# A change to a kernel

A Trainium2 kernel in Tile for eight cores. Each change is traced through the code before it is run; then its result is given, and at the end why.

## The inputs

From the reference program:

~~~python
D_MODEL = 1024
BATCH = 1
SEQ = 128
DEPTH = 1
DEC_BATCH = 1
DEC_SEQ = 1024
PAST_LEN = 128
GRID_W = 64
CHUNK = 128
D_G = 1024
G_HEADS = 8
G_DIM = D_G // G_HEADS
D_RNN = 1024
LRU_HEADS = 16
LRU_DIM = D_RNN // LRU_HEADS
CONV_W = 4
CONV_PAD_L = 2
LRU_C = 8.0
D_FF = 4 * D_MODEL
N_MOD = 6
EPS = 1e-6
SPLITS = [D_G, 2 * D_G, 2 * D_G + D_RNN, 2 * D_G + 2 * D_RNN, 2 * D_G + 2 * D_RNN + D_MODEL]
IN_COLS = 2 * D_G + 2 * D_RNN + 2 * D_MODEL
kernel_name = "hybrid_gmlp_rglru_diffusion_step"
_drawn_inputs = setup_float32
def setup_float32(seed: int = 0) -> dict:
    key = jax.random.key(0)
    ks = jax.random.split(key, 32)
    nrm = lambda k, s, sc: jax.random.normal(k, s, jnp.float32) * sc
    p_lam = jax.random.uniform(ks[20], (DEPTH, 2, D_RNN), jnp.float32, 0.9, 0.999)
    return {
        'x_prompt': nrm(ks[0], (BATCH, SEQ, D_MODEL), 1.0),
        'x_sample': nrm(ks[1], (DEC_BATCH, DEC_SEQ, D_MODEL), 1.0),
        'state_lru': nrm(ks[2], (DEC_BATCH, DEPTH, 2, D_RNN), 0.5),
        'c': nrm(ks[3], (DEC_BATCH, D_MODEL), 1.0),
        'c_ctx': nrm(ks[4], (D_MODEL,), 1.0),
        'w_ada': nrm(ks[5], (DEPTH, D_MODEL, N_MOD * D_MODEL), 0.5 * D_MODEL ** -0.5),
        'b_ada': nrm(ks[6], (DEPTH, N_MOD * D_MODEL), 0.01),
        'g_pre_mix': 1.0 + nrm(ks[7], (DEPTH, D_MODEL), 0.05),
        'g_post_mix': 1.0 + nrm(ks[8], (DEPTH, D_MODEL), 0.05),
        'g_pre_mlp': 1.0 + nrm(ks[9], (DEPTH, D_MODEL), 0.05),
        'g_post_mlp': 1.0 + nrm(ks[10], (DEPTH, D_MODEL), 0.05),
        'w_in': nrm(ks[11], (DEPTH, D_MODEL, IN_COLS), D_MODEL ** -0.5),
        'g_sgu': 1.0 + nrm(ks[12], (DEPTH, D_G), 0.05),
        'w_sp': nrm(ks[13], (DEPTH, G_HEADS, CHUNK, CHUNK), CHUNK ** -0.5),
        'b_sp': 1.0 + nrm(ks[14], (DEPTH, G_HEADS, CHUNK), 0.05),
        'conv_w': nrm(ks[15], (DEPTH, CONV_W, D_RNN), CONV_W ** -0.5),
        'conv_b': nrm(ks[16], (DEPTH, D_RNN), 0.01),
        'w_ra': nrm(ks[17], (DEPTH, 2, LRU_HEADS, LRU_DIM, LRU_DIM), LRU_DIM ** -0.5),
        'b_ra': nrm(ks[18], (DEPTH, 2, D_RNN), 0.1),
        'w_ri': nrm(ks[19], (DEPTH, 2, LRU_HEADS, LRU_DIM, LRU_DIM), LRU_DIM ** -0.5),
        'b_ri': nrm(ks[21], (DEPTH, 2, D_RNN), 0.1),
        'lam': jnp.log(p_lam) - jnp.log1p(-p_lam),
        'w_br_g': nrm(ks[22], (DEPTH, D_G, D_MODEL), D_G ** -0.5),
        'w_br_r': nrm(ks[23], (DEPTH, D_RNN, D_MODEL), D_RNN ** -0.5),
        'w_out': nrm(ks[24], (DEPTH, D_MODEL, D_MODEL), D_MODEL ** -0.5),
        'w_ff1': nrm(ks[25], (DEPTH, D_MODEL, D_FF), D_MODEL ** -0.5),
        'w_ff2': nrm(ks[26], (DEPTH, D_FF, D_MODEL), D_FF ** -0.5),
    }
def setup_float32(seed=0):
    import zlib
    import numpy as np
    out = dict(_drawn_inputs(seed))
    spreads = {}
    factors = {'state_lru': 7.429,
     'g_post_mix': 4.33,
     'g_pre_mlp': 3.628,
     'g_post_mlp': 4.108,
     'g_sgu': 7.947,
     'b_sp': 8.0,
     'b_ra': 2.868}
    for name, (base, spread) in spreads.items():
        noise = np.random.default_rng([zlib.crc32(name.encode()), seed]).standard_normal(out[name].shape)
        drawn = base * np.exp(spread * noise) if base else spread * noise
        out[name] = __import__('jax').numpy.asarray(drawn.astype(out[name].dtype))
    for name, factor in factors.items():
        out[name] = (out[name] * factor).astype(out[name].dtype)
    return out
def setup_inputs():
    return {k: jnp.asarray(v).astype(jnp.bfloat16) for k, v in setup_float32(0).items()}
~~~

## The kernel

This version passes the check below. Parts that the changes do not touch are left out, as marked.

~~~python
from contextlib import ExitStack
from concourse import mybir, bass
from concourse.libnrt import PhysicalAddress, get_dma_mask_from_physical, logical_to_physical_core_id
from concourse.masks import make_identity
BF = mybir.dt.bfloat16
F32 = mybir.dt.float32
AF = mybir.ActivationFunctionType
OP = mybir.AluOpType
ET = mybir.EngineType
AX = ("core_a", "core_b", "hbm")
EPS = 1e-6
def input_shard_spec():
    return {
        "c": (None, AX),
        "c_ctx": (AX,),
        "w_ada": (None, AX, None),
        "state_lru": (None, None, None, AX),
        "g_sgu": (None, AX),
        "w_sp": (None, AX, None, None),
        "b_sp": (None, AX, None),
        "conv_w": (None, None, AX),
        "conv_b": (None, AX),
# ... lines 23 to 30 left out
def kernel(tc, ins, outs):
    nc = tc.nc
    P = 128
    NO = 144
    NH = (64, 80)
    HL = ((0, 64), (64, 144))
    FL = ((0, 88), (88, 144))
    pid = nc.partition_id()
    SYNC = mybir.DependencyInfo(mybir.DependencyClass.Sync, mybir.DependencyReason.DATA)
    xp, xsamp = ins["x_prompt"][0], ins["x_sample"][0]
    out_p, out_s, out_st = outs[0][0], outs[1][0], outs[2][0, 0]
    with ExitStack() as es:
        cst = es.enter_context(tc.sbuf_pool(name="cst", bufs=1))
        big = es.enter_context(tc.sbuf_pool(name="big", bufs=1))
        ps = es.enter_context(tc.psum_pool(name="ps", bufs=1))
        def zbank(dt=F32, name="zb"):
            return ps.tile([P, 512 if dt == F32 else 1024], dt, name=name, tag="z", bufs=6)
        def sbank(shape, dt=F32, name="sbk"):
            return ps.tile(shape, dt, name=name, tag="s", bufs=2)
        sx_all = cst.tile([P, 8, 2], F32, name="sx_all")
        ss_all = cst.tile([P, 8, 9], F32, name="ss_all")
        ag_all = cst.tile([P, 8, 2, NO], BF, name="ag_all")
        yg_all = cst.tile([P, 8, NO], BF, name="yg_all")
        yr_all = cst.tile([P, 8, NO], BF, name="yr_all")
        h2p = [cst.tile([P, 8, n], BF, name=f"h2p{i}") for i, n in enumerate(NH)]
        fr = [cst.tile([P, 8, hi - lo], BF, name=f"fr{i}") for i, (lo, hi) in enumerate(FL)]
        st_all = cst.tile([2, 8, P], BF, name="st_all")
        tok_all = cst.tile([P, 8, 1], F32, name="tok_all")
        wbr2 = [big.tile([P, 8, 1024], BF, name=f"wb{i}") for i in range(2)]
        wbg, wbr = wbr2
        mod1_all = wbr[:, :, 0:64].bitcast(F32)
        mod2_all = wbr[:, :, 64:192].bitcast(F32)
# ... lines 63 to 66 left out
        sems = list(cc.sems)
        es.enter_context(tc.manual_schedule(engines={ET.PE, ET.Activation, ET.DVE, ET.Pool, ET.SP}))
        def allgather(dst, src, sem, pat="R p f -> S p R f"):
            inc = cc.remote_dma_broadcast_einops(dst[:], src[:], remote_sem=sem, repeat=pat)
            cc.wait_inc(sem, inc, acquire=[dst[:]])
        def alltoall(dst, src, sem, pat="R p S f -> S p R f"):
            inc = cc.remote_dma_broadcast_einops(dst[:], src[:], remote_sem=sem, rearrange=pat)
            cc.wait_inc(sem, inc, acquire=[dst[:]])
        def arms():
            for arm in tc.SwitchCoreId([ET.Pool], n=128):
                me = arm.logical % 8
                def target(r):
                    pd = logical_to_physical_core_id(arm.logical - me + r, arm.node_id_4 & 1, trn_type="TRN2")
                    pa = PhysicalAddress.from_phys(pd)
                    return dict(pid=pa.pnc, routing_id=pa.rid, dma_engine_mask=get_dma_mask_from_physical(arm.pa.phys, pd))
                yield me, target
        def to_partner(dst, src, sem):
            for me, target in arms():
                cc.remote_dma(dst[:], src, remote_sem=sem, **target(me ^ 1))
            cc.wait_inc(sem, 16, acquire=[dst[:]])
        chain = []
        def bigload(out, in_, depth=3, after=None):
            d = nc.sync.dma_start(out=out, in_=in_)
            if len(chain) >= depth:
                tc.add_manual_dep(d.ins, chain[-depth].ins.name, SYNC, reason="load depth")
            if after is not None:
                tc.add_manual_dep(d.ins, after.ins.name, SYNC, reason="leave the queues to the exchange")
            chain.append(d)
        U, V, XR, GR, GA, GB = range(6)
        rvc = cst.tile([4, P], BF, name="rvc")
        rvb = cst.tile([56, P], BF, name="rvb")
        rv2 = cst.tile([11, P], BF, name="rv2")
        rv3 = cst.tile([24, P], BF, name="rv3", tag="rvb")
# ... lines 100 to 103 left out
        ada1 = [big.tile([P, 1024], BF, name=f"ada1{m}", tag=f"w{6 + m}") for m in range(2)]
# ... lines 105 to 108 left out
        xt = big.tile([P, 9, 1024], BF, name="xt", tag="xt")
        xo_row = big.tile([P, 1024], BF, name="xo_row", tag="th2")
        nc.sync.dma_start(out=xo_row[:], in_=xsamp[bass.ds(pid * 128, 128), :])
        nc.sync.dma_start(out=xt[:, 8], in_=xp)
        XS = xsamp.rearrange("(i p) d -> p i d", p=P)
        wsrc = ins["w_in"][0].rearrange("(k p) n -> p k n", p=P)
        win = [big.tile([P, 8, P], BF, name=f"win{m}", tag=f"w{m}") for m in range(6)]
        def load_w(m):
            bigload(win[m][:], wsrc[:, :, bass.ds(pid * 128 + m * 1024, 128)])
# ... lines 118 to 123 left out
        xo_rowp = big.tile([16, 1024], BF, name="xo_rowp", tag="th3")
        bigload(xo_rowp[:], xp[bass.ds(pid * 16, 16), :])
        load_w(GA)
        ada2 = big.tile([P, 4096], BF, name="ada2", tag="ada2")
        load_w(U)
        for h in range(2):
            bigload(ada2[:, 2048 * h:2048 * h + 2048], wada[:, 2048 + 2048 * h:4096 + 2048 * h])
        load_w(GB)
        load_w(GR)
        for j, nm in enumerate(("g_post_mix", "g_pre_mlp", "g_post_mlp")):
            nc.sync.dma_start(out=rv3[8 * j:8 * j + 8, :], in_=ins[nm][0].rearrange("(k p) -> k p", p=P))
        def load_br(t, nm):
            src = ins[nm][0].rearrange("(k p) n -> p k n", p=P)
            for h in range(4):
                bigload(t[:, 2 * h:2 * h + 2], src[:, 2 * h:2 * h + 2])
        load_br(wbg, "w_br_g")
        wout = [big.tile([P, 1024], BF, name=f"wout{k}", tag=f"w{k}") for k in (6, 7)]
        ident = cst.tile([P, P], BF, name="ident")
        make_identity(nc, ident[:])
        ones = cst.tile([P, P], BF, name="ones")
        nc.vector.memset(ones[:], 1.0)
        mhalf = cst.tile([P, 16], F32, name="mhalf")
        nc.vector.memset(mhalf[:], -0.5)
        epst = cst.tile([P, 1], F32, name="epst")
        nc.vector.memset(epst[:], EPS)
        wblk = cst.tile([P, 4, P], BF, name="wblk")
        nc.vector.memset(wblk[:], 0.0)
        rowt = cst.tile([P, 256], BF, name="rowt")
        nc.vector.memset(rowt[:], 0.0)
        xrb = big.tile([P, 1158], BF, name="xrb", tag="xrb")
# ... lines 154 to 161 left out
        warm = cst.tile([P, 1], F32, name="warm")
        tpc = sbank([P, 4], BF, "tpc")
        nc.tensor.transpose(tpc[:], rvc[:], ident[0:4, 0:4])
        v4 = cst.tile([P, 4], F32, name="v4")
        nc.vector.tensor_copy(v4[:], tpc[:])
        thc = cst.tile([P, 2], F32, name="thc")
        nc.scalar.activation(thc[:], v4[:, 0:2], AF.Tanh, scale=0.5)
        lam = v4[:, 2:4]
        sp = cst.tile([P, 8], F32, name="sp")
        nc.vector.tensor_scalar(sp[:, 0:2], lam, -1.0, None, OP.mult)
        tch = cst.tile([P, 2], F32, name="tch")
        nc.vector.scalar_tensor_tensor(tch[:], thc[:], 1.0, v4[:, 0:2], OP.add, OP.mult)
        nc.vector.tensor_tensor(sp[:, 2:4], lam, sp[:, 0:2], OP.min)
        scT = cst.tile([P, 2], BF, name="scT")
# ... lines 176 to 180 left out
        v1 = cst.tile([P, 56], F32, name="v1")
        nc.vector.tensor_copy(v1[:], tpb[:])
        cs = cst.tile([P, 2], F32, name="cs")
        ncs = cst.tile([P, 2], F32, name="ncs")
        def modpart(w, n, dst):
            for t in range(n):
                nc.tensor.matmul(dst[:, 2 * t:2 * t + 2], lhsT=w(t), rhs=scT[:], start=True, stop=True, skip_group_check=True)
        pm1 = sbank([P, 32], name="pm1")
        modpart(lambda t: ada1[t // 8][:, 128 * (t % 8):128 * (t % 8) + 128], 16, pm1)
        m1p = cst.tile([P, 32], F32, name="m1p", tag="mp")
        nc.vector.tensor_copy(m1p[:], pm1[:])
        allgather(mod1_all, m1p, sems[0])
        ssx = cst.tile([P, 3], F32, name="ssx")
        rsx = cst.tile([P, 9], F32, name="rsx")
        junk = big.tile([P, 2, 1024], BF, name="junk", tag="L5")
# ... lines 196 to 205 left out
        wsp = cst.tile([P, P], BF, name="wsp", tag="wsp")
# ... lines 207 to 209 left out
        xo = big.tile([P, 8, NO], BF, name="xo")
# ... lines 211 to 222 left out
        v2 = cst.tile([P, 35], F32, name="v2")
# ... lines 224 to 226 left out
        hS = big.tile([P, 8, 1152], BF, name="hS", tag="hS")
        xs = [big.tile([P, 2, 1024], BF, name=f"xs{j}", tag=f"L{j}") for j in range(5)]
        def xst(i):
            return xs[i // 2][:, i % 2]
        def scale_x(i, act=False):
            if act:
                nc.scalar.activation(xst(i), xt[:, i], AF.Copy, scale=rsx[:, i:i + 1])
            else:
                nc.vector.tensor_scalar(xst(i), xt[:, i], rsx[:, i:i + 1], None, OP.mult)
        A1 = cst.tile([P, 8, 2], F32, name="A1")
        m1 = cst.tile([P, 16, 2], F32, name="m1", tag="ms")
        def evict(k, lo, hi, c, src, act):
            if act:
                nc.scalar.activation(hS[:, k, lo:hi], src, AF.Identity, scale=A1[:, k, c:c + 1], bias=m1[:, k, c:c + 1])
            else:
                nc.vector.tensor_scalar(hS[:, k, lo:hi], src, A1[:, k, c:c + 1], m1[:, k, c:c + 1], OP.mult, OP.add)
        def modsum(dst, src, o):
            nc.vector.tensor_reduce(dst.rearrange("p n c -> p (n c)"), src.rearrange("p r n -> p n r"), mybir.AxisListType.X, OP.add)
            nc.vector.tensor_tensor(dst, dst, v1[:, o:o + dst.shape[1]].unsqueeze(2).broadcast_to(list(dst.shape)), OP.add)
# ... lines 246 to 255 left out
        def tr_bank(i0, j):
            tp = zbank(BF)
            tpv = tp[:].rearrange("p (k t) -> p k t", k=2)
            for k in range(2):
                for i in range(4):
                    nc.tensor.transpose(tpv[:, k, 128 * i:128 * i + 128], xst(i0 + i)[:, 128 * (2 * j + k):128 * (2 * j + k) + 128], ident[:])
            return tpv
# ... lines 263 to 274 left out
        PIECES = ((0, 512), (512, 1024), (1024, 1152))
        def zpiece(m, lo, hi):
            zp = zbank()
            for k in range(8):
                nc.tensor.matmul(zp[:, 0:hi - lo], lhsT=win[m][:, k, :], rhs=hS[:, k, lo:hi], start=(k == 0), stop=(k == 7))
            return zp
        W = 1155
        xr_ps = {}
        def xr_mm(j):
            xr_ps[j] = zpiece(XR, *PIECES[j])
        def xr_ev(j):
            lo, hi = PIECES[j]
            off = 2 + lo if lo < 1024 else 1029
            nc.scalar.copy(xrb[:, off:off + hi - lo], xr_ps[j][:, 0:hi - lo])
        gv = big.tile([P, 9, P], BF, name="gv", tag="gv")
        gsq = big.tile([P, 9, P], BF, name="gsq", tag="gsq")
        ssv = cst.tile([P, 9], F32, name="ssv")
        v_ps = {}
        def v_mm(c0, c1):
            zp = zbank()
            for c in range(c0, c1):
                for k in range(8):
                    nc.tensor.matmul(zp[:, 128 * (c - c0):128 * (c - c0) + 128], lhsT=hS[:, k, 128 * c:128 * c + 128],
                                     rhs=win[V][:, k, :], start=(k == 0), stop=(k == 7))
            v_ps[c0] = zp
        def v_ev(c0, c1):
            nc.scalar.activation(gv[:, c0:c1], v_ps[c0][:, 0:128 * (c1 - c0)].rearrange("p (c f) -> p c f", f=P), AF.Gelu_apprx_tanh)
# ... lines 302 to 307 left out
        dg = cst.tile([P, 4, P], BF, name="dg")
        for k in range(4):
            nc.vector.tensor_scalar(dg[:, k], ident[:], convw[:, k:k + 1], None, OP.mult)
        hb = cst.tile([P, 4], F32, name="hb")
# ... lines 312 to 317 left out
        xc = big.tile([P, W], BF, name="xc", tag="xc")
        GP = ((0, 512), (512, 1024), (1024, W))
        def conv(j):
            lo, hi = GP[j]
            zp = zbank()
            for k in range(4):
                nc.tensor.matmul(zp[:, 0:hi - lo], lhsT=dg[:, k], rhs=xrb[:, lo + k:hi + k], start=(k == 0), stop=(k == 3))
            nc.vector.tensor_scalar(xc[:, lo:hi], zp[:, 0:hi - lo], convb, None, OP.add)
        th = [big.tile([P, W], F32, name=f"th{g}", tag=f"L{2 + g}") for g in range(2)]
        th += [big.tile([P, W], BF, name=f"th{g}", tag=f"th{g}") for g in (2, 3)]
        def gate(g, j):
            lo, hi = GP[j]
            gp = zbank()
            nc.tensor.matmul(gp[:, 0:hi - lo], lhsT=wblk[:, g, :], rhs=xc[:, lo:hi], start=True, stop=True)
            nc.scalar.activation(th[g][:, lo:hi], gp[:, 0:hi - lo], AF.Tanh, bias=hb[:, g:g + 1], scale=0.5)
# ... lines 333 to 354 left out
        wspT = cst.tile([P, P], BF, name="wspT")
# ... lines 356 to 358 left out
        gbc = cst.tile([P, P], BF, name="gbc", tag="wsp")
# ... lines 360 to 362 left out
        m2p = cst.tile([P, 64], F32, name="m2p", tag="mp")
# ... lines 364 to 366 left out
        vn = big.tile([P, 9, P], BF, name="vn", tag="vn")
        nc.gpsimd.tensor_tensor(vn[:], gv[:], gbc[:].unsqueeze(1).broadcast_to([P, 9, P]), OP.mult)
        nc.vector.tensor_copy(m2p[:], pm2[:])
        allgather(mod2_all, m2p, sems[3])
        for d in range(2):
            nc.vector.scalar_tensor_tensor(th[2 + d][:], th[2 + d][:], 1.0, xc[:], OP.add, OP.mult)
        av = [big.tile([P, W], F32, name=f"av{d}", tag=f"L{d}") for d in range(2)]
        ty = [big.tile([P, W], F32, name=f"ty{d}", tag=f"L{4 + d}") for d in range(2)]
        ag = big.tile([P, 8, 2, NO], BF, name="ag", tag="ag")
        yg = big.tile([P, 8, NO], BF, name="yg", tag="yg")
        yr = big.tile([P, 8, NO], BF, name="yr", tag="yr")
        gu = big.tile([P, 1152], BF, name="gu", tag="gu")
        ggr = big.tile([P, 1152], BF, name="ggr", tag="ggr")
        def slots(t, lo, hi):
            return t[:, lo // 128:hi // 128, 0:128] if lo < 1024 else t[:, :, 128:144]
        def pview(ap, lo):
            return ap.rearrange("p (s t) -> p s t", t=128 if lo < 1024 else 16)
        for d in range(2):
            nc.scalar.activation(ty[d][:], th[d][:], AF.Tanh, bias=cs[:, d:d + 1], scale=cs[:, d:d + 1])
        for d in range(2):
            nc.scalar.activation(av[d][:], th[d][:], AF.Exp, bias=ncs[:, d:d + 1], scale=ncs[:, d:d + 1])
        def decay(d):
            nc.vector.tensor_tensor(th[d][:], av[d][:], av[d][:], OP.mult)
            nc.vector.scalar_tensor_tensor(ty[d][:], th[d][:], 1.0, ty[d][:], OP.add, OP.mult)
        def raw_z(dst, m, idx):
            lo, hi = PIECES[idx]
            zp = zpiece(m, lo, hi)
            if dst is ag:
                nc.vector.tensor_copy(slots(ag[:, :, 0], lo, hi), pview(zp[:, 0:hi - lo], lo))
            else:
                nc.vector.tensor_copy(dst[:, lo:hi], zp[:, 0:hi - lo])
        raw_z(ag, GA, 0)
        raw_z(ag, GA, 1)
        decay(0)
        raw_z(ag, GA, 2)
        decay(1)
        tpv3 = sbank([P, 24], BF, "tpv3")
        nc.tensor.transpose(tpv3[:], rv3[:], ident[0:24, 0:24])
        nc.vector.tensor_copy(v2[:, 0:24], tpv3[:])
        rv = cst.tile([P, 9], F32, name="rv")
        nc.vector.tensor_reduce(rv[:], ss_all[:].rearrange("p r c -> p c r"), mybir.AxisListType.X, OP.add)
        nc.vector.tensor_scalar(rv[:], rv[:], 1.0 / 1024, EPS, OP.mult, OP.add)
        nc.gpsimd.tensor_tensor(rv[:], rv[:], mhalf[:, 0:9], OP.pow)
        M2 = cst.tile([P, 32, 2], F32, name="M2", tag="ms")
        modsum(M2[:], mod2_all, 16)
        load_br(wbr, "w_br_r")
        coef = cst.tile([P, 4, 8, 2], F32, name="coef")
        def vecb(o):
            return v2[:, o:o + 8].unsqueeze(2).broadcast_to([P, 8, 2])
        nc.vector.scalar_tensor_tensor(coef[:, 0], M2[:, 0:8], 0.5, vecb(0), OP.mult, OP.mult)
        nc.vector.tensor_copy(coef[:, 1], M2[:, 8:16])
        nc.vector.scalar_tensor_tensor(coef[:, 2], M2[:, 16:24], 1.0, vecb(8), OP.add, OP.mult)
        nc.vector.tensor_tensor(coef[:, 3], M2[:, 24:32], vecb(16), OP.mult)
        raw_z(gu, U, 0)
        raw_z(gu, U, 1)
        raw_z(gu, U, 2)
        for c in range(9):
            nc.vector.tensor_scalar(vn[:, c], vn[:, c], rv[:, c:c + 1], None, OP.mult)
        for d in range(2):
            nc.scalar.activation(ty[d][:], ty[d][:], AF.Sqrt, scale=0.25)
        def spatial(idx):
            lo, hi = PIECES[idx]
            c0, c1 = lo // 128, hi // 128
            n = c1 - c0
            zp = zbank()
            nc.tensor.matmul(zp[:, 0:128 * n], lhsT=ones[:], rhs=rowt[:, 0:128].unsqueeze(1).broadcast_to([P, n, P]), start=True, stop=False,
                             skip_group_check=True)
            for c in range(c0, c1):
                nc.tensor.matmul(zp[:, 128 * (c - c0):128 * (c - c0) + 128], lhsT=vn[:, c], rhs=wspT[:], start=False, stop=(c == c1 - 1),
                                 skip_group_check=True)
            return zp
        hv = [big.tile([P, W], BF, name=f"hv{d}", tag=f"L{2 + d}") for d in range(2)]
        def scan(d):
            a, b, h, h0 = av[d], ty[d], hv[d], v2[:, 33 + d:34 + d]
            if d == 0:
                nc.vector.tensor_tensor_scan(h[:, 0:1024], a[:, 0:1024], b[:, 0:1024], h0, OP.mult, OP.add)
                nc.vector.tensor_tensor_scan(h[:, 1027:W], a[:, 1027:W], b[:, 1027:W], 0.0, OP.mult, OP.add)
            else:
                nc.vector.tensor_tensor_scan(h[:, 1023::-1], a[:, 1023::-1], b[:, 1023::-1], h0, OP.mult, OP.add)
                nc.vector.tensor_tensor_scan(h[:, W - 1:1026:-1], a[:, W - 1:1026:-1], b[:, W - 1:1026:-1], 0.0, OP.mult, OP.add)
        def drive(d):
            nc.vector.scalar_tensor_tensor(ty[d][:], ty[d][:], 0.5e-6, th[2 + d][:], OP.max, OP.mult)
        drive(0)
        scan(0)
        nc.scalar.activation(gu[:], gu[:], AF.Gelu_apprx_tanh)
        for idx in range(3):
            lo, hi = PIECES[idx]
            zp = zpiece(GB, lo, hi)
            nc.scalar.activation(slots(ag[:, :, 1], lo, hi), pview(zp[:, 0:hi - lo], lo), AF.Tanh, scale=0.5)
        nc.scalar.activation(ag[:, :, 0], ag[:, :, 0], AF.Tanh, scale=0.5)
        sps = [spatial(idx) for idx in range(3)]
        for idx in range(3):
            lo, hi = PIECES[idx]
            nc.vector.tensor_tensor(slots(yg, lo, hi), pview(gu[:, lo:hi], lo), pview(sps[idx][:, 0:hi - lo], lo), OP.mult)
        drive(1)
        alltoall(yg_all, yg, sems[5])
        alltoall(ag_all, ag, sems[4], "R p S j f -> S p R j f")
        for idx in range(3):
            lo, hi = PIECES[idx]
            zp = zpiece(GR, lo, hi)
            nc.scalar.activation(ggr[:, lo:hi], zp[:, 0:hi - lo], AF.Gelu_apprx_tanh)
        nc.scalar.activation(warm[:], epst[:], AF.Sqrt)
        scan(1)
        st2 = cst.tile([P, 2], BF, name="st2")
        nc.vector.tensor_tensor(hv[0][:, 0:1024], hv[0][:, 0:1024], hv[1][:, 0:1024], OP.add)
        nc.vector.tensor_copy(st2[:, 0:1], hv[0][:, W - 1:W])
        nc.vector.tensor_copy(st2[:, 1:2], hv[1][:, 1027:1028])
        nc.vector.tensor_tensor(hv[0][:, 1027:W], hv[0][:, 1027:W], hv[1][:, 1027:W], OP.add)
        for lo, hi in ((0, 1024), (1024, 1152)):
            o = lo if lo == 0 else 1027
            yr_op = nc.vector.tensor_tensor(slots(yr, lo, hi), pview(hv[0][:, o:o + hi - lo], lo), pview(ggr[:, lo:hi], lo), OP.mult)
        alltoall(yr_all, yr, sems[6])
        worder = (6, 7, XR, V, GA, GB, U, GR)
        wout += [big.tile([P, 1024], BF, name=f"wout{k}", tag=f"w{k}") for k in worder[2:]]
        src = ins["w_out"][0].rearrange("(k p) n -> p k n", p=P)
        ff1 = big.tile([P, 8, 2048], BF, name="ff1")
        ff2 = [big.tile([P, 8, 1024], BF, name=f"ff2{h}", tag=("xt", "hS")[h]) for h in range(2)]
        src1 = ins["w_ff1"][0].rearrange("(k p) n -> p k n", p=P)
        src2 = ins["w_ff2"][0].rearrange("(k p) n -> p k n", p=P)
        for k in range(7):
            bigload(wout[k][:], src[:, k])
        bigload(wout[7][:], src[:, 7], after=yr_op)
        for k in range(8):
            bigload(ff1[:, k], src1[:, k])
        for h in range(8):
            bigload(ff2[h // 4][:, 2 * (h % 4):2 * (h % 4) + 2], src2[:, 2 * h:2 * h + 2])
        cx = [big.tile([P, 8, NO], dt, name=f"cx{q}", tag=tg) for q, (dt, tg) in
              enumerate(((F32, "L4"), (F32, "L5"), (F32, "ag"), (BF, "xc")))]
        for q in (0, 2, 1, 3):
            nc.gpsimd.tensor_copy(cx[q][:, :, 0:128], coef[:, q, :, 0:1].broadcast_to([P, 8, 128]))
            nc.gpsimd.tensor_copy(cx[q][:, :, 128:144], coef[:, q, :, 1:2].broadcast_to([P, 8, 16]))
        def full(dt, name, tag):
            return big.tile([P, 8, NO], dt, name=name, tag=tag)
        TB1, TB2 = full(F32, "tb1", "L0"), full(F32, "tb2", "L1")
        X1, TT = full(F32, "x1", "L2"), full(F32, "t", "L3")
        MGT, SQ = full(BF, "mg", "gu"), full(BF, "sq", "gv")
        H2 = [big.tile([P, 8, n], BF, name=f"h2{i}", tag=("vn", "gsq")[i]) for i, n in enumerate(NH)]
        def stage(lhs, rhs, nk, n, m0, m1):
            zp = zbank()
            for m in range(m0, m1):
                for k in range(nk):
                    nc.tensor.matmul(zp[:, (m - m0) * n:(m - m0 + 1) * n], lhsT=lhs(k, m), rhs=rhs(k), start=(k == 0), stop=(k == nk - 1))
            return zp[:, 0:(m1 - m0) * n].rearrange("p (m t) -> p m t", t=n)
        def cols(w):
            return lambda k, m: w[:, k, 128 * m:128 * m + 128]
        MG = (((0, 8),), ((0, 4), (4, 8)))
        def branch(t, w, src, j, i, g):
            (lo, hi), (m0, m1) = HL[i], MG[i][g]
            zv = stage(cols(w), lambda k: src[:, k, lo:hi], 8, hi - lo, m0, m1)
            nc.vector.scalar_tensor_tensor(t[:, m0:m1, lo:hi], ag_all[:, m0:m1, j, lo:hi], 1.0, zv, OP.add, OP.mult)
        def branch_r(i, g):
            (lo, hi), (m0, m1) = HL[i], MG[i][g]
            branch(TB2, wbr, yr_all, 1, i, g)
            nc.vector.tensor_tensor(MGT[:, m0:m1, lo:hi], TB1[:, m0:m1, lo:hi], TB2[:, m0:m1, lo:hi], OP.add)
        def ssum(lo, hi):
            sps = sbank([P, hi - lo], name="ssps")
            for m in range(8):
                nc.tensor.matmul(sps[:], lhsT=ones[:], rhs=SQ[:, m, lo:hi], start=(m == 0), stop=(m == 7))
            return sps
        def rstd(sps, tag):
            n = sps.shape[1]
            r = cst.tile([P, n], F32, name=f"rst{tag}", tag="rst", bufs=2)
            nc.scalar.activation(r[:], sps[:], AF.Sqrt, scale=1.0 / 1024, bias=epst[:])
            nc.vector.reciprocal(r[:], r[:])
            return r[:].unsqueeze(1).broadcast_to([P, 8, n])
        zo = {}
        def outproj(i, g):
            (lo, hi), (m0, m1) = HL[i], MG[i][g]
            zo[i, g] = stage(lambda k, m: wout[k][:, 128 * m:128 * m + 128], lambda k: MGT[:, worder_k(k), lo:hi], 8, hi - lo, m0, m1)
            nc.scalar.activation(SQ[:, m0:m1, lo:hi], zo[i, g], AF.Square, scale=0.5)
        def out_ev(i, g):
            (lo, hi), (m0, m1) = HL[i], MG[i][g]
            nc.vector.tensor_tensor(TT[:, m0:m1, lo:hi], zo[i, g], cx[0][:, m0:m1, lo:hi], OP.mult)
        def worder_k(k):
            return k
        def mid1(i, sps):
            lo, hi = HL[i]
            r = rstd(sps, f"a{i}")
            nc.vector.tensor_tensor(TT[:, :, lo:hi], TT[:, :, lo:hi], r, OP.mult)
            nc.vector.tensor_tensor(X1[:, :, lo:hi], TT[:, :, lo:hi], xo[:, :, lo:hi], OP.add)
            nc.scalar.activation(SQ[:, :, lo:hi], X1[:, :, lo:hi], AF.Square)
            nc.vector.tensor_tensor(TT[:, :, lo:hi], X1[:, :, lo:hi], cx[2][:, :, lo:hi], OP.mult)
        def mid2(i, sps):
            lo, hi = HL[i]
            r = rstd(sps, f"b{i}")
            nc.vector.tensor_tensor(TT[:, :, lo:hi], TT[:, :, lo:hi], r, OP.mult)
            nc.vector.tensor_tensor(H2[i][:], TT[:, :, lo:hi], cx[1][:, :, lo:hi], OP.add)
            to_partner(h2p[i], H2[i][:], sems[7 + i])
        ft2 = big.tile([P, 2, 16, NO], BF, name="ft2", tag="ada2")
        fto, ftp = ft2[:, 0], ft2[:, 1]
        nrl = [0]
        def ff1_group(ft, src, i, m0, m1):
            lo, hi = HL[i]
            n = hi - lo
            zv = stage(cols(ff1), lambda k: src[:, k], 8, n, m0, m1)
            nrl[0] += 1
            rl = big.tile([P, m1 - m0, n], BF, name=f"rl{n}", tag=("rl", "xrb")[nrl[0] % 2])
            nc.scalar.activation(rl[:], zv, AF.Relu)
            nc.vector.tensor_tensor(ft[:, m0:m1, lo:hi], rl[:], rl[:], OP.mult)
# ... lines 566 to 581 left out
        tok = cst.tile([P, 1], F32, name="tok")
# ... lines 583 to 586 left out
        for m0 in (0, 8):
            ff1_group(fto, H2[0], 0, m0, m0 + 8)
        sB2 = ssum(*HL[1])
        mid2(1, sB2)
        for m0 in (0, 8):
            ff1_group(ftp, h2p[0], 0, m0, m0 + 8)
        for m0 in range(0, 16, 4):
            ff1_group(fto, H2[1], 1, m0, m0 + 4)
        x1b = full(BF, "x1b", "yr")
        nc.gpsimd.tensor_copy(x1b[:], X1[:])
        x1row = big.tile([P, 2, 1024], BF, name="x1row", tag="L1")
        tp = zbank(BF)
        for k in range(8):
            nc.tensor.transpose(tp[0:88, 128 * k:128 * k + 128], x1b[:, k, 0:88], ident[:])
        nc.scalar.copy(x1row[0:88, 0], tp[0:88, :])
        tp = zbank(BF)
        for k in range(8):
            o = 64 * (k // 4)
            nc.tensor.transpose(tp[o:o + 64, 128 * (k % 4):128 * (k % 4) + 128], x1b[:, k, 80:144], ident[:])
        nc.scalar.copy(x1row[:, 1, 0:512], tp[:, 0:512])
        tps = sbank([2, P], BF, name="tps")
        nc.tensor.transpose(tps[:], st2[:], ident[:])
        strow = cst.tile([2, P], BF, name="strow")
        nc.vector.tensor_copy(strow[:], tps[:])
        allgather(st_all, strow, sems[11])
        for m0 in range(0, 16, 4):
            ff1_group(ftp, h2p[1], 1, m0, m0 + 4)
        nc.sync.dma_start(out=out_st.rearrange("s (r p) -> s r p", p=P), in_=st_all[:])
        yrow = [big.tile([88, 1024], BF, name="yrow0", tag="th2"), big.tile([128, 512], BF, name="yrow1", tag="th3")]
        for t in yrow:
            nc.gpsimd.tensor_copy(t[:, 0:8], tok_all[0:t.shape[0], :, 0])
        GB2 = full(BF, "gf", "gu")
        fs = [big.tile([P, 8, hi - lo], BF, name=f"fs{i}", tag=("yg", "vn")[i]) for i, (lo, hi) in enumerate(FL)]
        def ff2_mm(ft, j, m0, m1, extra=None):
            lo, hi = FL[j]
            n = hi - lo
            zp = zbank()
            for m in range(m0, m1):
                o = zp[:, (m - m0) * n:(m - m0 + 1) * n]
                for k in range(16):
                    nc.tensor.matmul(o, lhsT=ff2[k // 8][:, k % 8, 128 * m:128 * m + 128], rhs=ft[:, k, lo:hi],
                                     start=(k == 0), stop=(k == 15 and extra is None))
                if extra is not None:
                    nc.tensor.matmul(o, lhsT=ident[:], rhs=extra[:, m], start=False, stop=True)
            return zp[:, 0:(m1 - m0) * n].rearrange("p (m t) -> p m t", t=n)
        def partner_mm(j, m0, m1):
            nc.scalar.copy(fs[j][:, m0:m1], ff2_mm(ftp, j, m0, m1))
            if m1 == 8:
                to_partner(fr[j], fs[j][:], sems[9 + j])
        def own_mm(j, m0, m1):
            lo, hi = FL[j]
            zv = ff2_mm(fto, j, m0, m1, fr[j])
            nc.scalar.activation(SQ[:, m0:m1, lo:hi], zv, AF.Square)
            nc.vector.tensor_tensor(GB2[:, m0:m1, lo:hi], zv, cx[3][:, m0:m1, lo:hi], OP.mult)
        def own_pe(j, ps2, m0, m1):
            lo, hi = ((0, 88), (80, 144))[j]
            n = hi - lo
            sps, tp = ps2
            for o in ((0,), (0, 64))[j]:
                for m in range(m0, m1):
                    nc.tensor.matmul(sps[o:o + n, :], lhsT=SQ[:, m, lo:hi], rhs=ones[:, 0:1], start=(m == 0), stop=(m == 7),
                                     skip_group_check=True)
            for k in range(m0, m1):
                o, c = (0, k) if j == 0 else (64 * (k // 4), k % 4)
                nc.tensor.transpose(tp[o:o + n, 128 * c:128 * c + 128], GB2[:, k, lo:hi], ident[:])
        def own_rows(j, ps2):
            np_ = (88, 128)[j]
            sps, tp = ps2
            w = (1024, 512)[j]
            r = cst.tile([P, 1], F32, name=f"rr{j}")
            nc.scalar.activation(r[0:np_, :], sps[0:np_, :], AF.Sqrt, scale=1.0 / 1024, bias=epst[0:np_, :])
            nc.vector.reciprocal(r[0:np_, :], r[0:np_, :])
            nc.vector.scalar_tensor_tensor(yrow[j][:], tp[0:np_, 0:w], r[0:np_, :], x1row[0:np_, j, 0:w], OP.mult, OP.add)
            dst = ydst[j]
            for me, target in arms():
                if me:
                    cc.remote_dma(dst[:, me], yrow[j][:], remote_sem=sems[13 + j], **target(0))
                else:
                    inc = sum(target(r)["dma_engine_mask"].bit_count() for r in range(1, 8))
                    cc.wait_inc(sems[13 + j], inc, acquire=[dst])
        ydst = [wbr2[0][0:88], wbr2[1][:, :, 0:512]]
        OS = out_s.rearrange("(r t) d -> t r d", t=128)
        OPR = out_p.rearrange("(r t) d -> t r d", t=16)
        t0 = sbank([P, 1], name="ssr"), None
        partner_mm(0, 0, 4)
        partner_mm(0, 4, 8)
        own_mm(0, 0, 4)
        own_mm(0, 4, 8)
        partner_mm(1, 0, 4)
        t0 = t0[0], zbank(BF)
        own_pe(0, t0, 0, 8)
        partner_mm(1, 4, 8)
        own_rows(0, t0)
        nc.scalar.dma_start(out=OS[0:88, 0], in_=yrow[0][:])
        nc.sync.dma_start(out=OS[0:88, 1:8], in_=ydst[0][:, 1:8])
        t1 = sbank([P, 1], name="ssr1"), zbank(BF)
        own_mm(1, 0, 4)
        own_mm(1, 4, 8)
        own_pe(1, t1, 0, 4)
        own_pe(1, t1, 4, 8)
        own_rows(1, t1)
        for h in range(2):
            c = slice(512 * h, 512 * h + 512)
            (nc.scalar, nc.sync)[h].dma_start(out=OS[88:128, 1:8, c], in_=ydst[1][64 * h + 8:64 * h + 48, 1:8])
            (nc.scalar, nc.sync)[h].dma_start(out=OPR[:, 1:8, c], in_=ydst[1][64 * h + 48:64 * h + 64, 1:8])
            (nc.scalar, nc.sync)[h].dma_start(out=OS[88:128, 0, c], in_=yrow[1][64 * h + 8:64 * h + 48])
            (nc.scalar, nc.sync)[h].dma_start(out=OPR[:, 0, c], in_=yrow[1][64 * h + 48:64 * h + 64])
~~~

## The check

Each version is built for the chip and then run in the instruction-level simulator with its race detector on. The run must end, and the outputs must be finite and agree with the reference within bounds. A version can fail by a data race, a semaphore race, a deadlock, NaN or inf, wrong values, a read of memory that it has not written, or a refusal by the build. The simulator fills memory that was never written with NaN and refuses most reads of bytes that still belong to an earlier tile. Tile gives a tile its slot at its first write; tiles of one tag take their slots in the order in which the code first writes them, while other ready work may be reordered; a deadlock over slots is found when the kernel is built.

## Change 1, to the kernel above

~~~diff
--- before.py
+++ after.py
@@ -34,7 +34,7 @@
     NO = 144
     NH = (64, 80)
     HL = ((0, 64), (64, 144))
-    FL = ((0, 88), (88, 144))
+    FL = ((0, 96), (96, 144))
     pid = nc.partition_id()
     SYNC = mybir.DependencyInfo(mybir.DependencyClass.Sync, mybir.DependencyReason.DATA)
     xp, xsamp = ins["x_prompt"][0], ins["x_sample"][0]
@@ -137,7 +137,6 @@
             for h in range(4):
                 bigload(t[:, 2 * h:2 * h + 2], src[:, 2 * h:2 * h + 2])
         load_br(wbg, "w_br_g")
-        wout = [big.tile([P, 1024], BF, name=f"wout{k}", tag=f"w{k}") for k in (6, 7)]
         ident = cst.tile([P, P], BF, name="ident")
         make_identity(nc, ident[:])
         ones = cst.tile([P, P], BF, name="ones")
@@ -376,7 +375,6 @@
         yg = big.tile([P, 8, NO], BF, name="yg", tag="yg")
         yr = big.tile([P, 8, NO], BF, name="yr", tag="yr")
         gu = big.tile([P, 1152], BF, name="gu", tag="gu")
-        ggr = big.tile([P, 1152], BF, name="ggr", tag="ggr")
         def slots(t, lo, hi):
             return t[:, lo // 128:hi // 128, 0:128] if lo < 1024 else t[:, :, 128:144]
         def pview(ap, lo):
@@ -386,42 +384,50 @@
         for d in range(2):
             nc.scalar.activation(av[d][:], th[d][:], AF.Exp, bias=ncs[:, d:d + 1], scale=ncs[:, d:d + 1])
         def decay(d):
-            nc.vector.tensor_tensor(th[d][:], av[d][:], av[d][:], OP.mult)
+            (nc.vector, nc.gpsimd)[d].tensor_tensor(th[d][:], av[d][:], av[d][:], OP.mult)
             nc.vector.scalar_tensor_tensor(ty[d][:], th[d][:], 1.0, ty[d][:], OP.add, OP.mult)
-        def raw_z(dst, m, idx):
+        for idx in range(3):
             lo, hi = PIECES[idx]
-            zp = zpiece(m, lo, hi)
-            if dst is ag:
-                nc.vector.tensor_copy(slots(ag[:, :, 0], lo, hi), pview(zp[:, 0:hi - lo], lo))
-            else:
-                nc.vector.tensor_copy(dst[:, lo:hi], zp[:, 0:hi - lo])
-        raw_z(ag, GA, 0)
-        raw_z(ag, GA, 1)
-        decay(0)
-        raw_z(ag, GA, 2)
-        decay(1)
-        tpv3 = sbank([P, 24], BF, "tpv3")
-        nc.tensor.transpose(tpv3[:], rv3[:], ident[0:24, 0:24])
-        nc.vector.tensor_copy(v2[:, 0:24], tpv3[:])
+            zp = zpiece(GA, lo, hi)
+            nc.scalar.activation(slots(ag[:, :, 0], lo, hi), pview(zp[:, 0:hi - lo], lo), AF.Tanh, scale=0.5)
+        def raw_u(idx):
+            lo, hi = PIECES[idx]
+            zp = zpiece(U, lo, hi)
+            nc.vector.tensor_copy(gu[:, lo:hi], zp[:, 0:hi - lo])
         rv = cst.tile([P, 9], F32, name="rv")
         nc.vector.tensor_reduce(rv[:], ss_all[:].rearrange("p r c -> p c r"), mybir.AxisListType.X, OP.add)
         nc.vector.tensor_scalar(rv[:], rv[:], 1.0 / 1024, EPS, OP.mult, OP.add)
         nc.gpsimd.tensor_tensor(rv[:], rv[:], mhalf[:, 0:9], OP.pow)
+        decay(0)
+        tpv3 = sbank([P, 24], BF, "tpv3")
+        nc.tensor.transpose(tpv3[:], rv3[:], ident[0:24, 0:24])
+        nc.vector.tensor_scalar(v2[:, 0:8], tpv3[:, 0:8], 0.5, None, OP.mult)
+        nc.vector.tensor_copy(v2[:, 8:24], tpv3[:, 8:24])
+        nc.vector.tensor_scalar(v1[:, 32:40], v1[:, 32:40], 1.0, None, OP.add)
+        raw_u(0)
+        decay(1)
+        raw_u(1)
+        raw_u(2)
+        for c in range(9):
+            nc.vector.tensor_scalar(vn[:, c], vn[:, c], rv[:, c:c + 1], None, OP.mult)
+        M4 = big.tile([P, 4, 64], F32, name="M4", tag="ggr")
         M2 = cst.tile([P, 32, 2], F32, name="M2", tag="ms")
-        modsum(M2[:], mod2_all, 16)
+        nc.gpsimd.tensor_tensor(M4[:], mod2_all[:, 0:4], mod2_all[:, 4:8], OP.add)
+        nc.gpsimd.tensor_tensor(M4[:, 0:2], M4[:, 0:2], M4[:, 2:4], OP.add)
+        nc.gpsimd.tensor_tensor(M4[:, 0], M4[:, 0], M4[:, 1], OP.add)
+        nc.gpsimd.tensor_tensor(M2[:], M4[:, 0].rearrange("p (n c) -> p n c", c=2), v1[:, 16:48].unsqueeze(2).broadcast_to([P, 32, 2]), OP.add)
+        worder = (6, 7, XR, V, GA, GB, U, GR)
+        wout = [big.tile([P, 1024], BF, name=f"wout{k}", tag=f"w{k}") for k in worder[:4]]
+        srco = ins["w_out"][0].rearrange("(k p) n -> p k n", p=P)
+        for k in range(4):
+            bigload(wout[k][:], srco[:, k])
         load_br(wbr, "w_br_r")
-        coef = cst.tile([P, 4, 8, 2], F32, name="coef")
+        coef = cst.tile([P, 3, 8, 2], F32, name="coef")
         def vecb(o):
             return v2[:, o:o + 8].unsqueeze(2).broadcast_to([P, 8, 2])
-        nc.vector.scalar_tensor_tensor(coef[:, 0], M2[:, 0:8], 0.5, vecb(0), OP.mult, OP.mult)
-        nc.vector.tensor_copy(coef[:, 1], M2[:, 8:16])
-        nc.vector.scalar_tensor_tensor(coef[:, 2], M2[:, 16:24], 1.0, vecb(8), OP.add, OP.mult)
-        nc.vector.tensor_tensor(coef[:, 3], M2[:, 24:32], vecb(16), OP.mult)
-        raw_z(gu, U, 0)
-        raw_z(gu, U, 1)
-        raw_z(gu, U, 2)
-        for c in range(9):
-            nc.vector.tensor_scalar(vn[:, c], vn[:, c], rv[:, c:c + 1], None, OP.mult)
+        for q, o, g in ((0, 0, 0), (1, 16, 8), (2, 24, 16)):
+            nc.gpsimd.tensor_tensor(coef[:, q], M2[:, o:o + 8], vecb(g), OP.mult)
+        ggr = big.tile([P, 1152], BF, name="ggr", tag="ggr")
         for d in range(2):
             nc.scalar.activation(ty[d][:], ty[d][:], AF.Sqrt, scale=0.25)
         def spatial(idx):
@@ -453,7 +459,6 @@
             lo, hi = PIECES[idx]
             zp = zpiece(GB, lo, hi)
             nc.scalar.activation(slots(ag[:, :, 1], lo, hi), pview(zp[:, 0:hi - lo], lo), AF.Tanh, scale=0.5)
-        nc.scalar.activation(ag[:, :, 0], ag[:, :, 0], AF.Tanh, scale=0.5)
         sps = [spatial(idx) for idx in range(3)]
         for idx in range(3):
             lo, hi = PIECES[idx]
@@ -476,29 +481,28 @@
             o = lo if lo == 0 else 1027
             yr_op = nc.vector.tensor_tensor(slots(yr, lo, hi), pview(hv[0][:, o:o + hi - lo], lo), pview(ggr[:, lo:hi], lo), OP.mult)
         alltoall(yr_all, yr, sems[6])
-        worder = (6, 7, XR, V, GA, GB, U, GR)
-        wout += [big.tile([P, 1024], BF, name=f"wout{k}", tag=f"w{k}") for k in worder[2:]]
-        src = ins["w_out"][0].rearrange("(k p) n -> p k n", p=P)
+        wout += [big.tile([P, 1024], BF, name=f"wout{k}", tag=f"w{k}") for k in worder[4:]]
         ff1 = big.tile([P, 8, 2048], BF, name="ff1")
         ff2 = [big.tile([P, 8, 1024], BF, name=f"ff2{h}", tag=("xt", "hS")[h]) for h in range(2)]
         src1 = ins["w_ff1"][0].rearrange("(k p) n -> p k n", p=P)
         src2 = ins["w_ff2"][0].rearrange("(k p) n -> p k n", p=P)
-        for k in range(7):
-            bigload(wout[k][:], src[:, k])
-        bigload(wout[7][:], src[:, 7], after=yr_op)
+        for k in range(4, 7):
+            bigload(wout[k][:], srco[:, k])
+        bigload(wout[7][:], srco[:, 7], after=yr_op)
         for k in range(8):
             bigload(ff1[:, k], src1[:, k])
         for h in range(8):
             bigload(ff2[h // 4][:, 2 * (h % 4):2 * (h % 4) + 2], src2[:, 2 * h:2 * h + 2])
         cx = [big.tile([P, 8, NO], dt, name=f"cx{q}", tag=tg) for q, (dt, tg) in
-              enumerate(((F32, "L4"), (F32, "L5"), (F32, "ag"), (BF, "xc")))]
+              enumerate(((BF, "L4"), (BF, "L5"), (BF, "ag"), (BF, "xc")))]
+        csrc = (coef[:, 0], M2[:, 8:16], coef[:, 1], coef[:, 2])
         for q in (0, 2, 1, 3):
-            nc.gpsimd.tensor_copy(cx[q][:, :, 0:128], coef[:, q, :, 0:1].broadcast_to([P, 8, 128]))
-            nc.gpsimd.tensor_copy(cx[q][:, :, 128:144], coef[:, q, :, 1:2].broadcast_to([P, 8, 16]))
+            nc.gpsimd.tensor_copy(cx[q][:, :, 0:128], csrc[q][:, :, 0:1].broadcast_to([P, 8, 128]))
+            nc.gpsimd.tensor_copy(cx[q][:, :, 128:144], csrc[q][:, :, 1:2].broadcast_to([P, 8, 16]))
         def full(dt, name, tag):
             return big.tile([P, 8, NO], dt, name=name, tag=tag)
-        TB1, TB2 = full(F32, "tb1", "L0"), full(F32, "tb2", "L1")
-        X1, TT = full(F32, "x1", "L2"), full(F32, "t", "L3")
+        TB1, TB2 = full(BF, "tb1", "L0"), full(BF, "tb2", "L1")
+        X1, TT = full(BF, "x1", "L2"), full(BF, "t", "L3")
         MGT, SQ = full(BF, "mg", "gu"), full(BF, "sq", "gv")
         H2 = [big.tile([P, 8, n], BF, name=f"h2{i}", tag=("vn", "gsq")[i]) for i, n in enumerate(NH)]
         def stage(lhs, rhs, nk, n, m0, m1):
@@ -525,9 +529,11 @@
             return sps
         def rstd(sps, tag):
             n = sps.shape[1]
-            r = cst.tile([P, n], F32, name=f"rst{tag}", tag="rst", bufs=2)
-            nc.scalar.activation(r[:], sps[:], AF.Sqrt, scale=1.0 / 1024, bias=epst[:])
-            nc.vector.reciprocal(r[:], r[:])
+            sd = cst.tile([P, n], F32, name=f"sd{tag}", tag="sd")
+            r = cst.tile([P, n], BF, name=f"rst{tag}", tag="rst", bufs=2)
+            nc.scalar.activation(sd[:], sps[:], AF.Sqrt, scale=1.0 / 1024, bias=epst[:])
+            with nc.allow_low_precision("row scale, as the activations it scales"):
+                nc.vector.reciprocal(r[:], sd[:])
             return r[:].unsqueeze(1).broadcast_to([P, 8, n])
         zo = {}
         def outproj(i, g):
@@ -592,18 +598,17 @@
             ff1_group(ftp, h2p[0], 0, m0, m0 + 8)
         for m0 in range(0, 16, 4):
             ff1_group(fto, H2[1], 1, m0, m0 + 4)
-        x1b = full(BF, "x1b", "yr")
-        nc.gpsimd.tensor_copy(x1b[:], X1[:])
         x1row = big.tile([P, 2, 1024], BF, name="x1row", tag="L1")
         tp = zbank(BF)
         for k in range(8):
-            nc.tensor.transpose(tp[0:88, 128 * k:128 * k + 128], x1b[:, k, 0:88], ident[:])
-        nc.scalar.copy(x1row[0:88, 0], tp[0:88, :])
+            nc.tensor.transpose(tp[0:96, 128 * k:128 * k + 128], X1[:, k, 0:96], ident[:])
+        nc.scalar.copy(x1row[0:96, 0], tp[0:96, :])
         tp = zbank(BF)
         for k in range(8):
             o = 64 * (k // 4)
-            nc.tensor.transpose(tp[o:o + 64, 128 * (k % 4):128 * (k % 4) + 128], x1b[:, k, 80:144], ident[:])
-        nc.scalar.copy(x1row[:, 1, 0:512], tp[:, 0:512])
+            nc.tensor.transpose(tp[o:o + 48, 128 * (k % 4):128 * (k % 4) + 128], X1[:, k, 96:144], ident[:])
+        for o in (0, 64):
+            nc.scalar.copy(x1row[o:o + 48, 1, 0:512], tp[o:o + 48, 0:512])
         tps = sbank([2, P], BF, name="tps")
         nc.tensor.transpose(tps[:], st2[:], ident[:])
         strow = cst.tile([2, P], BF, name="strow")
@@ -612,34 +617,34 @@
         for m0 in range(0, 16, 4):
             ff1_group(ftp, h2p[1], 1, m0, m0 + 4)
         nc.sync.dma_start(out=out_st.rearrange("s (r p) -> s r p", p=P), in_=st_all[:])
-        yrow = [big.tile([88, 1024], BF, name="yrow0", tag="th2"), big.tile([128, 512], BF, name="yrow1", tag="th3")]
+        yrow = [big.tile([96, 1024], BF, name="yrow0", tag="th2"), big.tile([112, 512], BF, name="yrow1", tag="th3")]
         for t in yrow:
             nc.gpsimd.tensor_copy(t[:, 0:8], tok_all[0:t.shape[0], :, 0])
         GB2 = full(BF, "gf", "gu")
         fs = [big.tile([P, 8, hi - lo], BF, name=f"fs{i}", tag=("yg", "vn")[i]) for i, (lo, hi) in enumerate(FL)]
-        def ff2_mm(ft, j, m0, m1, extra=None):
+        def ff2_mm(ft, j, m0, m1):
             lo, hi = FL[j]
             n = hi - lo
             zp = zbank()
             for m in range(m0, m1):
-                o = zp[:, (m - m0) * n:(m - m0 + 1) * n]
                 for k in range(16):
-                    nc.tensor.matmul(o, lhsT=ff2[k // 8][:, k % 8, 128 * m:128 * m + 128], rhs=ft[:, k, lo:hi],
-                                     start=(k == 0), stop=(k == 15 and extra is None))
-                if extra is not None:
-                    nc.tensor.matmul(o, lhsT=ident[:], rhs=extra[:, m], start=False, stop=True)
+                    nc.tensor.matmul(zp[:, (m - m0) * n:(m - m0 + 1) * n], lhsT=ff2[k // 8][:, k % 8, 128 * m:128 * m + 128], rhs=ft[:, k, lo:hi],
+                                     start=(k == 0), stop=(k == 15), skip_group_check=True)
             return zp[:, 0:(m1 - m0) * n].rearrange("p (m t) -> p m t", t=n)
-        def partner_mm(j, m0, m1):
+        def partner_mm(j, m0, m1, sem):
             nc.scalar.copy(fs[j][:, m0:m1], ff2_mm(ftp, j, m0, m1))
-            if m1 == 8:
-                to_partner(fr[j], fs[j][:], sems[9 + j])
+            to_partner(fr[j][:, m0:m1], fs[j][:, m0:m1], sem)
+        own_z = {}
         def own_mm(j, m0, m1):
+            own_z[j, m0] = ff2_mm(fto, j, m0, m1)
+        def own_ev(j, m0, m1):
             lo, hi = FL[j]
-            zv = ff2_mm(fto, j, m0, m1, fr[j])
+            zv = own_z[j, m0]
+            nc.tensor.matmul(zv, lhsT=ident[:], rhs=fr[j][:, m0:m1], start=False, stop=True, skip_group_check=True)
             nc.scalar.activation(SQ[:, m0:m1, lo:hi], zv, AF.Square)
             nc.vector.tensor_tensor(GB2[:, m0:m1, lo:hi], zv, cx[3][:, m0:m1, lo:hi], OP.mult)
         def own_pe(j, ps2, m0, m1):
-            lo, hi = ((0, 88), (80, 144))[j]
+            lo, hi = FL[j]
             n = hi - lo
             sps, tp = ps2
             for o in ((0,), (0, 64))[j]:
@@ -650,9 +655,9 @@
                 o, c = (0, k) if j == 0 else (64 * (k // 4), k % 4)
                 nc.tensor.transpose(tp[o:o + n, 128 * c:128 * c + 128], GB2[:, k, lo:hi], ident[:])
         def own_rows(j, ps2):
-            np_ = (88, 128)[j]
             sps, tp = ps2
             w = (1024, 512)[j]
+            np_ = (96, 112)[j]
             r = cst.tile([P, 1], F32, name=f"rr{j}")
             nc.scalar.activation(r[0:np_, :], sps[0:np_, :], AF.Sqrt, scale=1.0 / 1024, bias=epst[0:np_, :])
             nc.vector.reciprocal(r[0:np_, :], r[0:np_, :])
@@ -664,30 +669,36 @@
                 else:
                     inc = sum(target(r)["dma_engine_mask"].bit_count() for r in range(1, 8))
                     cc.wait_inc(sems[13 + j], inc, acquire=[dst])
-        ydst = [wbr2[0][0:88], wbr2[1][:, :, 0:512]]
+        ydst = [wbr2[0][0:96], wbr2[1][0:112, :, 0:512]]
         OS = out_s.rearrange("(r t) d -> t r d", t=128)
         OPR = out_p.rearrange("(r t) d -> t r d", t=16)
         t0 = sbank([P, 1], name="ssr"), None
-        partner_mm(0, 0, 4)
-        partner_mm(0, 4, 8)
+        partner_mm(0, 0, 4, sems[9])
+        partner_mm(0, 4, 8, sems[9])
         own_mm(0, 0, 4)
         own_mm(0, 4, 8)
-        partner_mm(1, 0, 4)
+        own_ev(0, 0, 4)
+        own_ev(0, 4, 8)
+        partner_mm(1, 0, 4, sems[10])
         t0 = t0[0], zbank(BF)
         own_pe(0, t0, 0, 8)
-        partner_mm(1, 4, 8)
         own_rows(0, t0)
-        nc.scalar.dma_start(out=OS[0:88, 0], in_=yrow[0][:])
-        nc.sync.dma_start(out=OS[0:88, 1:8], in_=ydst[0][:, 1:8])
+        nc.scalar.dma_start(out=OS[0:96, 0], in_=yrow[0][:])
+        partner_mm(1, 4, 8, sems[15])
+        nc.sync.dma_start(out=OS[0:96, 1:8], in_=ydst[0][:, 1:8])
         t1 = sbank([P, 1], name="ssr1"), zbank(BF)
         own_mm(1, 0, 4)
+        own_ev(1, 0, 4)
         own_mm(1, 4, 8)
+        own_ev(1, 4, 8)
         own_pe(1, t1, 0, 4)
         own_pe(1, t1, 4, 8)
         own_rows(1, t1)
-        for h in range(2):
-            c = slice(512 * h, 512 * h + 512)
-            (nc.scalar, nc.sync)[h].dma_start(out=OS[88:128, 1:8, c], in_=ydst[1][64 * h + 8:64 * h + 48, 1:8])
-            (nc.scalar, nc.sync)[h].dma_start(out=OPR[:, 1:8, c], in_=ydst[1][64 * h + 48:64 * h + 64, 1:8])
-            (nc.scalar, nc.sync)[h].dma_start(out=OS[88:128, 0, c], in_=yrow[1][64 * h + 8:64 * h + 48])
-            (nc.scalar, nc.sync)[h].dma_start(out=OPR[:, 0, c], in_=yrow[1][64 * h + 48:64 * h + 64])
+        for own in (True, False):
+            for h in range(2):
+                c, o = slice(512 * h, 512 * h + 512), 64 * h
+                eng = (nc.scalar, nc.sync)[h]
+                r = 0 if own else slice(1, 8)
+                src = yrow[1] if own else ydst[1][:, 1:8]
+                eng.dma_start(out=OS[96:128, r, c], in_=src[o:o + 32])
+                eng.dma_start(out=OPR[:, r, c], in_=src[o + 32:o + 48])
~~~

### Trace

1. The diff, in order:
- `FL` becomes (0,96),(96,144), so `fr`, `fs` and `yrow` change shape.
- The early `wout` pair and the early `ggr` are removed.
- `decay(1)` squares on Pool. GA goes through Tanh straight from PSUM into `ag`. `raw_u` replaces `raw_z`.
- `v2[:, 0:8]` is halved and `v1[:, 32:40]` gains 1.0.
- `M4` (tag `ggr`) and Pool adds replace `modsum` for `M2`. `coef` has three planes.
- `wout[0..3]` load earlier, in tags w6, w7, w2, w1.
- `cx`, `TB1`, `TB2`, `X1` and `TT` become BF. `rstd` gets `sd` and a BF result. `x1b` goes.
- `x1row` comes from 96-row and 48-row transposes.
- `ff2_mm` loses `extra`. `own_ev` adds `fr` later, over the whole bank view. `partner_mm` sends halves on `sems[9]`, `sems[9]`, `sems[10]`, `sems[15]`.
- The output slices follow the 96/48 split.

2. Do the new row splits cover 144 columns? Piece 0 is tokens 0..95. Piece 1 is tokens 96..127 plus 16 prompt rows, 48 in all. For piece 1, `o` is 0 and 64, so rows are 0..47 and 64..111, inside 112. Each output takes `src[o:o + 32]` then `src[o + 32:o + 48]`, which is 32 sample and 16 prompt rows. `x1row` copies rows o..o+47 for both offsets. Rows 48..63 of `tp`, `sps` and `x1row` are however read by `own_rows` with `np_` = 112, and `own_pe` writes only 0..47 and 64..111.

3. Does that gap matter? `sps[0:np_, :]` and `tp[0:np_, 0:w]` include partitions 48..63. In `x1row`, tag L1, those rows of the second plane are not written either. The values are not selected by the final DMAs, but `yrow[1]` ships them. Whether earlier bytes in those banks make this a refused read is a real suspicion: the tiles `ssr1` and `t1[1]` are new, and no write in them reaches rows 48..63. It stays open as a possible read of unwritten data.

4. Are the modulation sums equal? `M4[:] = mod2_all[:, 0:4] + mod2_all[:, 4:8]`, then 2, then 1: eight ranks. The bias is `v1[:, 16:48]`, 32 entries. Entry 32 of `v1` is entry 16 of `M2`, so the `+1.0` lands on `M2[:, 16:24]`, which formerly got `1.0, ... OP.add`. The 0.5 moves to `v2[:, 0:8]`. `csrc` is (`coef[:,0]`, `M2[:, 8:16]`, `coef[:,1]`, `coef[:,2]`), matching planes 0 to 3. All operands on Pool are SBUF. Closed by these lines.

5. `M4` is 4*64*4 = 1024 bytes in tag `ggr`, against 2304 for `ggr`. Its last read is the `M2` line, and `ggr` is first written at the GR activation later. `load_br(wbr, ...)` overwrites `mod2_all` after the first `M4` add; that is a tracked dependency. No cycle shows.

6. `wout[2]` and `wout[3]` reuse w2 and w1. XR and V are consumed by `xr_mm` and `v_mm`, whose calls are in left-out lines; `gv` is read before this point, so V's matmuls precede. GA, GB, U and GR remain in `worder[4:]`, allocated after their last use.

7. BF intermediates: `TT`, `X1` and the row scale are rounded, under `allow_low_precision` for the reciprocal. `tensor_tensor` with one PSUM input remains legal. `X1[:, k, 0:96]` is BF, so the transpose into `zbank(BF)` has matching dtypes.

8. Do the half exchanges share a semaphore safely? Both halves of piece 0 increment `sems[9]` by 16. Core B's first wait needs 16. Core A issues its second half once its own first wait passes, which says B's data landed at A, not that A's first data landed at B. The Trainium skill's DMA page warns that two in-flight DMAs on one semaphore let mixed increments reach the count. So a semaphore race is possible here if the second half starts early. On equal timing the first half has 384 columns' worth of matmul and a copy between sends. Possible, dependent on schedule and on how `wait_inc` is tracked. `sems[10]` and `sems[15]` are separate.

9. Does `own_mm` then `own_ev` still accumulate? Take j = 0, m0 = 0: n = 96, one F32 bank of 512 columns, M = 128, so all four quadrants.
- m = 0: k = 0 has `start=(k == 0)`, clears the bank's bits and writes columns 0..95; k = 1..15 add. Bits are set on 0..95.
- m = 1: k = 0 starts again and clears the bits of the whole bank, columns 0..95 included; then 96..191 are set.
- m = 2: the same; only 192..287 are set.
- m = 3: only 288..383 are set. Data in 0..287 remain, with bits clear.

10. `own_ev` then issues `matmul(zv, lhsT=ident[:], rhs=fr[j][:, m0:m1], start=False, stop=True, ...)` over columns 0..383. By the Trainium skill's PSUM page, a start clears bits over the entire 2 KiB bank on the quadrants written, and a matmul without it overwrites where the bit is clear. So columns 0..287 become `fr` alone; only 288..383 become own plus partner.

11. Did the old code have this? There, `matmul(o, ..., rhs=extra[:, m], start=False, stop=True)` ran inside the loop over m, before the next start cleared the bits. The deferral creates the loss. `skip_group_check=True` silences a group check; it does not preserve bits. Nothing sets the bits of columns 0..287 again before `own_ev`.

12. The same holds for m0 = 4 and for j = 1: n = 48, columns 0..143 of 192 lose the own half. Six of eight 128-feature blocks of the FF output hold only the partner's partial sum. `SQ` and `GB2` read it, `own_rows` normalises it, and the rows go to `out_s` and `out_p`. All values are finite, and half of the FF sum is missing.

13. Other accumulations: `spatial` starts once over the whole piece, then adds, which the bits allow. `own_pe` uses quadrants 0–1 and 2–3 for o = 0 and 64 with one column each, and 48 rows round up to 64, so there is no cross-clearing. `stage` finishes each m before the next.

14. Ranking. The lost own half follows on every schedule from the flags. The shared `sems[9]` depends on timing, and on whether the detector orders the remote sends. The 48..63 rows depend on how unwritten rows are treated. The likeliest result is a run that ends with finite outputs far from the reference in the FF term; a semaphore race is the main alternative.

Verdict before the run: it gives wrong values (chance of passing: 4 in 100).

### Result

The version failed with a semaphore race.

~~~text
concourse.bass_interp.WorkerRaceCondition: Worker process crashed during simulation: 1 (exit code 1), 7 (exit code 1), 8 (exit code 1)
Worker 1 raised bass_rust.SemaphoreRace: core 1 (I-2552) increments semaphore 110:collective_9_88 from 16 to 32 and is ordered neither after PE (I-2806)'s wait for it >= 16 nor after core 1 (I-2356) (incremented it to 16), which that wait counted: on hardware it may land first and be what that wait saw instead.
(The other workers' errors are in this exception's `raised`, and on stderr.)
~~~

## Trying a fix

Step 8 found it: core 1's I-2356 and I-2552 are the halves on `sems[9]` (110:collective_9_88); the peer's I-2806 is `own_ev`'s wait. Half two moves to `sems[3]`, whose waits precede the peer's H2 send. Steps 9 to 12 and 2 to 3 are mended too.

~~~diff
--- before.py
+++ after.py
@@ -607,7 +607,6 @@
         for k in range(8):
             o = 64 * (k // 4)
-            nc.tensor.transpose(tp[o:o + 48, 128 * (k % 4):128 * (k % 4) + 128], X1[:, k, 96:144], ident[:])
-        for o in (0, 64):
-            nc.scalar.copy(x1row[o:o + 48, 1, 0:512], tp[o:o + 48, 0:512])
+            nc.tensor.transpose(tp[o:o + 64, 128 * (k % 4):128 * (k % 4) + 128], X1[:, k, 80:144], ident[:])
+        nc.scalar.copy(x1row[:, 1, 0:512], tp[:, 0:512])
         tps = sbank([2, P], BF, name="tps")
         nc.tensor.transpose(tps[:], st2[:], ident[:])
@@ -618,5 +617,5 @@
             ff1_group(ftp, h2p[1], 1, m0, m0 + 4)
         nc.sync.dma_start(out=out_st.rearrange("s (r p) -> s r p", p=P), in_=st_all[:])
-        yrow = [big.tile([96, 1024], BF, name="yrow0", tag="th2"), big.tile([112, 512], BF, name="yrow1", tag="th3")]
+        yrow = [big.tile([96, 1024], BF, name="yrow0", tag="th2"), big.tile([128, 512], BF, name="yrow1", tag="th3")]
         for t in yrow:
             nc.gpsimd.tensor_copy(t[:, 0:8], tok_all[0:t.shape[0], :, 0])
@@ -630,5 +629,5 @@
                 for k in range(16):
                     nc.tensor.matmul(zp[:, (m - m0) * n:(m - m0 + 1) * n], lhsT=ff2[k // 8][:, k % 8, 128 * m:128 * m + 128], rhs=ft[:, k, lo:hi],
-                                     start=(k == 0), stop=(k == 15), skip_group_check=True)
+                                     start=(m == m0 and k == 0), stop=(k == 15), skip_group_check=True)
             return zp[:, 0:(m1 - m0) * n].rearrange("p (m t) -> p m t", t=n)
         def partner_mm(j, m0, m1, sem):
@@ -645,5 +644,5 @@
             nc.vector.tensor_tensor(GB2[:, m0:m1, lo:hi], zv, cx[3][:, m0:m1, lo:hi], OP.mult)
         def own_pe(j, ps2, m0, m1):
-            lo, hi = FL[j]
+            lo, hi = ((0, 96), (80, 144))[j]
             n = hi - lo
             sps, tp = ps2
@@ -658,5 +657,5 @@
             sps, tp = ps2
             w = (1024, 512)[j]
-            np_ = (96, 112)[j]
+            np_ = (96, 128)[j]
             r = cst.tile([P, 1], F32, name=f"rr{j}")
             nc.scalar.activation(r[0:np_, :], sps[0:np_, :], AF.Sqrt, scale=1.0 / 1024, bias=epst[0:np_, :])
@@ -670,10 +669,10 @@
                     inc = sum(target(r)["dma_engine_mask"].bit_count() for r in range(1, 8))
                     cc.wait_inc(sems[13 + j], inc, acquire=[dst])
-        ydst = [wbr2[0][0:96], wbr2[1][0:112, :, 0:512]]
+        ydst = [wbr2[0][0:96], wbr2[1][:, :, 0:512]]
         OS = out_s.rearrange("(r t) d -> t r d", t=128)
         OPR = out_p.rearrange("(r t) d -> t r d", t=16)
         t0 = sbank([P, 1], name="ssr"), None
         partner_mm(0, 0, 4, sems[9])
-        partner_mm(0, 4, 8, sems[9])
+        partner_mm(0, 4, 8, sems[3])
         own_mm(0, 0, 4)
         own_mm(0, 4, 8)
@@ -701,4 +700,4 @@
                 r = 0 if own else slice(1, 8)
                 src = yrow[1] if own else ydst[1][:, 1:8]
-                eng.dma_start(out=OS[96:128, r, c], in_=src[o:o + 32])
-                eng.dma_start(out=OPR[:, r, c], in_=src[o + 32:o + 48])
+                eng.dma_start(out=OS[96:128, r, c], in_=src[o + 16:o + 48])
+                eng.dma_start(out=OPR[:, r, c], in_=src[o + 48:o + 64])
~~~

The first count on `sems[3]` is waited for by the `M4` add and the `wbr` loads, both needed before a core sends H2, so the peer's later half is ordered. One start per bank lets `own_ev` add in every column. Columns 80..143 fill all 128 rows, so no gap is read. The risks are a left-out use of `sems[3]`, a stricter rule on reusing a semaphore, and BF rounding; none outweighs the closed faults. Chance of passing: 77 in 100.

The patched version passed the check.

The check met no race, refusal or wrong value; the patched version was not run on a chip. The patch cures the fault and keeps both halves of piece 0. It gives up the 48-row layout of the second piece: columns 80..95 are computed again. No run tested the start flag or the row hunks alone. The order behind the reuse of `sems[3]` passes through left-out calls of `branch`, so that link was likely, not read.

## Why change 1 failed

The deciding rule is the message's: a remote increment that is ordered neither after the wait nor after the increments which that wait counted can be what the wait sees. As called here, `cc.wait_inc` declares the count and itself holds no engine, so it put nothing between the two sends. Before the change, `if m1 == 8` sent each piece once, one push of 16 per slot.

On a chip this does harm: the Trainium skill's DMA page reports stale data on trn2 when two DMAs in flight share a semaphore, and the message agrees. PE could read part of `fr[0][:, 0:4]` early. This kernel's chip behaviour: not run.

The trace in hindsight. Step 8 reached the pair but weakened it: "Core A issues its second half once its own first wait passes". That was assumed; `cc.wait_inc(sem, 16, acquire=[dst[:]])` holds later uses of `dst`, and the second send is none: it reads `fs` and writes the peer's other half. Step 14 then says the race "depends on timing". The detector needs a missing order, not an unlucky schedule, and the two calls with `sems[9]` print that.

Step 14 also misranked. Wrong values show when outputs are compared, whereas `own_ev(0, 0, 4)` meets the semaphore earlier.

The cleared bits of steps 9 to 12 are a sound second fault, but no run showed it alone. The patched version lacks it: `start=(m == m0 and k == 0)`. Step 3 left its rows 48 to 63 open, but by the check as stated their read is refused: `x1row` takes tag `L1`, and its unwritten bytes there belong to an earlier tile. No run reached that read, and the patched version writes the rows from the 80:144 slices, as the original kernel did.

To carry over. When one transfer to a peer is split into several, count the increments per semaphore slot and ask what orders the second increment after the receiver's wait for the first, or after the first increment itself; either order is enough, and a declared `wait_inc` gives neither. Rank a race the detector meets mid-run above wrong values found at the end.
